# A change to a kernel

A Trainium2 kernel in raw Bass. Each change is traced through the code before it is run; then its result is given, and at the end why.

## The inputs

From the reference program:

~~~python
D_MODEL = 2048
BATCH = 1
SEQ = 256
DEPTH = 1
MIX_WIDTH = D_MODEL
GROUP_DIM = 128
CONV_WIDTH = MIX_WIDTH // 2
GM_WIDTH = MIX_WIDTH - CONV_WIDTH
CONV_GROUPS = CONV_WIDTH // GROUP_DIM
GM_HEADS = GM_WIDTH // GROUP_DIM
CONV_K = 3
CHUNK = 128
D_FF = 256 * math.ceil(8 * D_MODEL / 3 / 256)
N_MEM = 256
XA_HEADS = 4
XA_HEAD_DIM = D_MODEL // XA_HEADS
IN_COLS = 3 * CONV_WIDTH + 2 * GM_WIDTH
EPS = 1e-6
kernel_name = "hybrid_conv_gmlp_macaron_xattn"
_drawn_inputs = setup_inputs
def setup_inputs(seed: int = 0) -> dict:
    key = jax.random.key(seed)
    ks = jax.random.split(key, 32)
    f32 = jnp.float32
    def w(k, shape, fan_in):
        return jax.random.normal(k, shape, f32) * (fan_in ** -0.5)
    def gain(k, shape):
        return 1.0 + 0.1 * jax.random.normal(k, shape, f32)
    L = DEPTH
    return {
        "x": jax.random.normal(ks[0], (BATCH, SEQ, D_MODEL), f32),
        "mem": jax.random.normal(ks[1], (BATCH, N_MEM, D_MODEL), f32),
        "g_ffn1": gain(ks[2], (L, D_MODEL)),
        "w_ffn1_in": w(ks[3], (L, D_MODEL, 2 * D_FF), D_MODEL),
        "w_ffn1_out": w(ks[4], (L, D_FF, D_MODEL), D_FF),
        "g_mix": gain(ks[5], (L, D_MODEL)),
        "w_mix_in": w(ks[6], (L, D_MODEL, IN_COLS), D_MODEL),
        "conv_w": w(ks[7], (L, CONV_K, CONV_WIDTH), CONV_K),
        "conv_b": 0.01 * jax.random.normal(ks[8], (L, CONV_WIDTH), f32),
        "g_gm_v": gain(ks[9], (L, GM_WIDTH)),
        "w_spatial": w(ks[10], (L, GM_HEADS, CHUNK, CHUNK), CHUNK),
        "b_spatial": 1.0 + 0.1 * jax.random.normal(ks[11], (L, GM_HEADS, CHUNK), f32),
        "w_mix_out": w(ks[12], (L, MIX_WIDTH, D_MODEL), MIX_WIDTH),
        "g_xattn": gain(ks[13], (L, D_MODEL)),
        "g_mem": gain(ks[14], (L, D_MODEL)),
        "w_xq": w(ks[15], (L, D_MODEL, D_MODEL), D_MODEL),
        "w_xk": w(ks[16], (L, D_MODEL, D_MODEL), D_MODEL),
        "w_xv": w(ks[17], (L, D_MODEL, D_MODEL), D_MODEL),
        "w_xo": w(ks[18], (L, D_MODEL, D_MODEL), D_MODEL),
        "g_ffn2": gain(ks[19], (L, D_MODEL)),
        "w_ffn2_in": w(ks[20], (L, D_MODEL, 2 * D_FF), D_MODEL),
        "w_ffn2_out": w(ks[21], (L, D_FF, D_MODEL), D_FF),
        "g_final": gain(ks[22], (D_MODEL,)),
    }
def setup_inputs(seed=0):
    import zlib
    import numpy as np
    out = dict(_drawn_inputs(seed))
    spreads = {}
    factors = {'conv_b': 8.0, 'g_xattn': 8.0, 'g_mem': 5.592, 'g_ffn2': 7.575}
    for name, (base, spread) in spreads.items():
        noise = np.random.default_rng([zlib.crc32(name.encode()), seed]).standard_normal(out[name].shape)
        drawn = base * np.exp(spread * noise) if base else spread * noise
        out[name] = __import__('jax').numpy.asarray(drawn.astype(out[name].dtype))
    for name, factor in factors.items():
        out[name] = (out[name] * factor).astype(out[name].dtype)
    return out
~~~

## The kernel

This version passes the check below. Parts that the changes do not touch are left out, as marked.

~~~python
from contextlib import ExitStack
import concourse.bass as bass
from concourse import mybir
ALU = mybir.AluOpType
ACT = mybir.ActivationFunctionType
AX_X = mybir.AxisListType.X
F32 = mybir.dt.float32
F32R = mybir.dt.float32r
P = 128
TOK = 2
SEQ = TOK * P
Q = 32
BLK = 512
GW = 2 * BLK
SETW = 4 * BLK
RAW = 7
RING = 5
LATE = 13
EPS = 1e-6
XA_HEADS = 4
X_PARTS = ((0, 2), (2, 4), (4, 8), (8, 12), (12, 16))
def starts(steps):
    at, n = {}, 0
    for name, k in steps:
        at[name] = n
        n += k
    return at
def build(nc, x, mem, g_ffn1, w_ffn1_in, w_ffn1_out, g_mix, w_mix_in, conv_w, conv_b, g_gm_v, w_spatial, b_spatial,
          w_mix_out, g_xattn, g_mem, w_xq, w_xk, w_xv, w_xo, g_ffn2, w_ffn2_in, w_ffn2_out, g_final, out):
    D = x.shape[2]
    KD = D // P
    FF = w_ffn1_out.shape[1]
    KF = FF // P
    FG = FF // BLK
    HEADS = w_spatial.shape[1]
    HALF = GW // P
    HD = D // XA_HEADS
    DT = HD // P
    SCALE = float(HD) ** -0.5
# ... lines 40 to 45 left out
    UNITS = dict(groups)
    SET = {name: i % 2 for i, (name, _) in enumerate(groups)}
    def done(group):
        return UNIT0[group] + UNITS[group]
    pool_units = [*range(UNIT0["mix_out0"] + 1, done("mix_out1"), 2), *range(UNIT0["q0"] + 5, UNIT0["q0"] + 13, 2)]
    LOW = {}
# ... lines 52 to 55 left out
    TURN = starts([("x0", 4), ("x1", 4)] + f1 + [("ffn1_out0", 4), ("ffn1_out1", 4), ("H", 4), ("B", 4),
                  ("U", 4), ("mix_out0", 4), ("mix_out1", 4), ("q0", 4), ("q1", 4),
                  ("k0", 4), ("p0", 2), ("k1", 4), ("p1", 2), ("xo0", 4), ("xo1", 4)] + f2)
    HI = starts([("x0", 4), ("x1", 4)] + f1 + [("ffn1_out0", 4), ("ffn1_out1", 4), ("U", 4), ("mix_out0", 4),
                ("mix_out1", 4), ("q0", 4), ("q1", 4), ("k0", 4), ("p0", 2), ("k1", 4),
                ("p1", 2), ("pv0", 4), ("pv1", 4), ("xo0", 4), ("xo1", 4)] + f2)
    TAKEN = starts([("x0", 4), ("x1", 4)] + f1 + [("ffn1_out0", 4), ("ffn1_out1", 4), ("U", 4),
                   ("mix_out0", 4), ("mix_out1", 4), ("q0", 4), ("q1", 4), ("k0", 4),
                   ("p0", 2), ("k1", 4), ("p1", 2), ("pv0", 4), ("pv1", 4), ("xo0", 4), ("xo1", 4)] + f2)
    STAGED = starts([(f"ffn1_in{g}", 2) for g in range(FG)] + [(n, 2) for n in (
        "ffn1_out0", "ffn1_out1", "H", "B", "U", "mix_out0", "mix_out1", "q0", "q1", "k0", "k1", "xo0", "xo1")]
        + [(f"ffn2_in{g}", 2) for g in range(FG)] + [("ffn2_out0", 2), ("ffn2_out1", 2 * TOK)])
    SQUARED = starts([(n, 2) for n in ("x0", "x1", "ffn1_out0", "ffn1_out1", "mix_out0", "mix_out1", "mem0", "mem1",
                                       "xo0", "xo1", "ffn2_out0")] + [("ffn2_out1", 2 * TOK)])
    NORM = starts([(n, 1) for n in ("x", "ffn1", "v", "mix", "mem", "xo", "final0", "final1")])
    BASE = (nc.sbuf_base + 31) // 32 * 32
    KB = 1024
    PITCH = 256
    place = {"at": BASE}
    def lane(at, to):
        return at + (to - at) % PITCH
    def put(name, shape, dt, at=None):
        size = 4
        for s in shape[1:]:
            size *= s
        if at is None:
            at = place["at"]
            place["at"] = at + (size + 31) // 32 * 32
        return nc.alloc_sbuf_tensor_at(name, shape, dt, offset=at)
    h = put("h", [P, TOK, D], F32)
    LANE = place["at"] % PITCH
    xT_hi = put("xT_hi", [P, KD, SEQ], F32R)
    xT_lo = put("xT_lo", [P, KD, SEQ], F32R)
    loads = lane(place["at"], LANE)
    raw = put("raw", [P, RAW, GW], F32)
    w_lo = put("w_lo", [P, RAW, GW], F32R, at=loads)
    w_hi = put("w_hi", [P, RING, GW], F32R)
    stage = put("stage", [P, TOK, GW], F32)
    scratch = put("scratch", [P, GW], F32)
    ident = put("ident", [P, P], F32)
# ... lines 96 to 138 left out
    ROW = starts([(n, k) for n, _, k in vectors])
    NROWS = sum(k for _, _, k in vectors)
    def col(name, k):
        return cols[:, ROW[name] + k:ROW[name] + k + 1]
    with ExitStack() as ctx:
        def sem(name):
            return ctx.enter_context(nc.semaphore(name))
        ps = ctx.enter_context(nc.psum_tensor("ps", [P, 2 * SETW], F32))
        def bank(s, c0, n):
            return ps[:, s * SETW + c0:s * SETW + c0 + n]
        raw_loaded = [sem(f"raw_loaded{i}") for i in range(RAW)]
        hi_ready = sem("hi_ready")
        lo_ready = sem("lo_ready")
        lo_pool = sem("lo_pool")
        unit_used = sem("unit_used")
        staged = sem("staged")
        turned = sem("turned")
        hi_taken = sem("hi_taken")
        taken = sem("taken")
        silu_ready = sem("silu_ready")
        squared = sem("squared")
        ms_ready = sem("ms_ready")
        root_ready = sem("root_ready")
        rstd_ready = sem("rstd_ready")
        dve_step = sem("dve_step")
        act_step = sem("act_step")
        x_loaded = [sem(f"x_loaded{i}") for i in range(len(X_PARTS))]
        first_half = sem("first_half")
        gain_loaded = sem("gain_loaded")
        rows_loaded = sem("rows_loaded")
        gv_loaded = sem("gv_loaded")
        ws_loaded = sem("ws_loaded")
        mem_loaded = sem("mem_loaded")
        gfin_loaded = sem("gfin_loaded")
        ident_zero = sem("ident_zero")
        ident_ready = sem("ident_ready")
        ws_masked = sem("ws_masked")
        ws_turned = sem("ws_turned")
        mem_turned = sem("mem_turned")
        mem_hi = sem("mem_hi")
        mem_split = sem("mem_split")
        rows_turned = sem("rows_turned")
        cols_ready = sem("cols_ready")
        c_taken = sem("c_taken")
# ... lines 183 to 203 left out
        block = ctx.enter_context(nc.Block())
        def ffn_in_src(w, col0):
            v = w[0].rearrange("(k p) (s n) -> k p s n", p=P, s=2)
            return lambda k: v[k][:, :, bass.ds(col0, BLK)]
        def cols_src(w, col0):
            v = w[0].rearrange("(k p) n -> k p n", p=P)
            return lambda k: v[k][:, col0:col0 + GW]
        @block.sync
        def _(sp):
            def load_units(src, unit0, n, k0=0):
                for k in range(k0, n):
                    u = unit0 + k
                    dst = raw[:, u % RAW, :]
                    if len(src(k).shape) == 3:
                        dst = dst.rearrange("p (s n) -> p s n", s=2)
                    if u >= RAW:
                        sp.wait_ge(unit_used, u - RAW + 1)
                    sp.dma_start(dst, src(k)).then_inc(raw_loaded[u % RAW], 16)
            def load_ffn_in(f, w, k0=0):
                u0 = UNIT0[f"ffn{f}_in0"]
                load_units(ffn_in_src(w, 0), u0, KD, k0)
                for i in range(FG // 2):
                    for j in range(2):
                        load_units(ffn_in_src(w, i * GW + (1 + j) * BLK), i * (2 * KD) + (u0 + (1 + j) * KD), KD)
            def load_pair(name, w, n):
                for c in range(2):
                    load_units(cols_src(w, c * GW), UNIT0[f"{name}{c}"], n)
            xv = x[0].rearrange("(t p) n -> p t n", p=P)
            first = ffn_in_src(w_ffn1_in, 0)
            def load_x(i):
                part = slice(X_PARTS[i][0] * P, X_PARTS[i][1] * P)
                sp.dma_start(h[:, :, part], xv[:, :, part]).then_inc(x_loaded[i], 16)
            load_x(0)
            load_units(first, 0, 1)
            load_x(1)
            load_units(first, 0, 2, 1)
            load_x(2)
            load_units(first, 0, 4, 2)
            load_x(3)
            load_x(4)
            load_ffn_in(1, w_ffn1_in, 4)
            load_pair("ffn1_out", w_ffn1_out, KF)
            for name, c in (("C", 1), ("H", 2), ("B", 0), ("V", 4), ("U", 3)):
                load_units(cols_src(w_mix_in, c * GW), UNIT0[name], KD)
            sp.wait_ge(gated, 4)
            sp.dma_start(mem_nat[:, :, :], mem[0].rearrange("(t p) n -> p t n", p=P)).then_inc(mem_loaded, 16)
            load_pair("mix_out", w_mix_out, KD)
            load_pair("q", w_xq, KD)
            load_pair("k", w_xk, KD)
            load_pair("v", w_xv, KD)
            load_pair("xo", w_xo, KD)
            sp.wait_ge(pv_done, 8)
            sp.dma_start(g_fin[:, :], g_final.partition_broadcast(P)).then_inc(gfin_loaded, 16)
            load_ffn_in(2, w_ffn2_in)
            load_pair("ffn2_out", w_ffn2_out, KF)
            ov = out[0].rearrange("(t p) n -> p t n", p=P)
            for c in range(2):
                sp.wait_ge(out_ready[c], 1)
                sp.dma_start(ov[:, 0, c * GW:(c + 1) * GW], h[:, 0, c * GW:(c + 1) * GW]).then_inc(out_stored, 16)
            for c in (0, 1, 3, 2):
                sp.wait_ge(end_ready[c], 1)
                sp.dma_start(ov[:, 1, c * BLK:(c + 1) * BLK], h[:, 1, c * BLK:(c + 1) * BLK]).then_inc(out_stored, 16)
            sp.wait_ge(out_stored, 16 * 6)
        @block.gpsimd
        def _(pool):
            pool.memset(ident[:, :], 0.0).then_inc(ident_zero, 1)
            pool.wait_ge(ident_zero, 1)
            pool.affine_select(out=ident[:, :], in_=ident[:, :], compare_op=ALU.not_equal, fill=1.0, base=0,
                               pattern=[[-1, P]], channel_multiplier=1).then_inc(ident_ready, 1)
            pool.wait_ge(ws_loaded, 16)
            pool.affine_select(out=ws[:, :, :], in_=ws[:, :, :], compare_op=ALU.is_ge, fill=0.0, base=0,
                               pattern=[[0, HEADS], [-1, P]], channel_multiplier=1).then_inc(ws_masked, 1)
            for u in pool_units:
                pool.wait_ge(hi_ready, u + 1)
                nc.gpsimd.tensor_tensor(w_lo[:, u % RAW, :], raw[:, u % RAW, :], w_hi[:, u % RING, :].bitcast(F32),
                                        ALU.subtract).then_inc(lo_pool, 1)
        @block.scalar
        def _(act):
            def hi_units(unit0, k0, k1):
                for k in range(k0, k1):
                    u = unit0 + k
                    act.wait_ge(raw_loaded[u % RAW], 16 * (u // RAW + 1))
                    if u >= RING:
                        act.wait_ge(unit_used, u - RING + 1)
                    nc.scalar.activation(w_hi[:, u % RING, :], raw[:, u % RAW, :], ACT.Copy).then_inc(hi_ready, 1)
            def hi_scaled(dst, k0, g, s, name, b0=0, b1=4):
                for b in range(b0, b1):
                    act.wait_ge(turned, TURN[name] + b + 1)
                    for j in range(2):
                        k = 2 * b + j
                        ins = nc.scalar.activation(dst[:, k0 + k, :], bank(s, k * SEQ, SEQ), ACT.Copy, scale=col(g, k0 + k))
                    ins.then_inc(hi_taken, 1)
            def hi_mem(c, k0, k1):
                act.wait_ge(mem_turned, c + 1)
                for k in range(c * HALF + k0, c * HALF + k1):
                    nc.scalar.activation(memT_hi[:, k, :], memT_nat[:, k, :], ACT.Copy,
                                         scale=col("g_mem", k)).then_inc(mem_hi, 1)
            def hi_plain(dst, k0, s, banks, ready, first, b0=0):
                for b in range(banks):
                    act.wait_ge(ready, first + b + 1)
                    nc.scalar.activation(dst[:, bass.ds(k0 + 2 * b, 2), :].rearrange("p k t -> p (k t)"),
                                         bank(s, (b0 + b) * BLK, BLK), ACT.Copy).then_inc(hi_taken, 1)
            def squares(src, c, name):
                for t in range(TOK):
                    if SQUARED[name] + t > 0:
                        act.wait_ge(squared, SQUARED[name] + t)
                    nc.scalar.activation(scratch[:, :], src[:, t, c * GW:(c + 1) * GW], ACT.Square,
                                         accum_out=ssq[:, c, t:t + 1]).then_inc(squared, 1)
            def root(norm, n):
                act.wait_ge(ms_ready, NORM[norm] + 1)
                nc.scalar.activation(small[:, 1, 0:n], small[:, 0, 0:n], ACT.Sqrt).then_inc(root_ready, 1)
            def silu(s, used):
                act.wait_ge(unit_used, used)
                for t in range(TOK):
                    nc.scalar.activation(scratch[:, t * BLK:(t + 1) * BLK], bank(s, t * GW, BLK), ACT.Silu,
                                         scale=rstd[:, t:t + 1]).then_inc(silu_ready, 1)
            def resid(name, c, dst, g, first, half, at=8):
                hi_units(first, 0, 4)
                act.wait_ge(staged, STAGED[name] + TOK)
                squares(h, c, name)
                hi_units(first, 4, at)
                hi_scaled(dst, c * HALF, g, half, name)
            def resid_turned(name, c, dst, g, first, half):
                hi_units(first, 0, 4)
                act.wait_ge(staged, STAGED[name] + TOK)
                squares(h, c, name)
                hi_units(first, 4, 7)
                hi_scaled(dst, c * HALF, g, half, name, 0, 2)
                hi_units(first, 7, 12)
                hi_scaled(dst, c * HALF, g, half, name, 2, 4)
            def ffn_in(f, norm):
                u0 = UNIT0[f"ffn{f}_in0"]
                act.wait_ge(rstd_ready, NORM[norm] + 1)
                for i in range(FG // 2):
                    for j in range(2):
                        unit0 = i * (2 * KD) + (u0 + (1 + j) * KD)
                        hi_units(unit0, 0, 4)
                        silu(j, unit0)
                        hi_units(unit0, 4, 11)
                        hi_plain(hidT_hi, i * 8 + 4 * j, j, 2, turned, i * 4 + (TURN[f"ffn{f}_in0"] + 2 * j))
                        hi_units(unit0, 11, KD)
            def ffn_out(f):
                last = f"ffn{f}_in{FG - 1}"
                u0 = UNIT0[f"ffn{f}_out0"]
                hi_units(u0, 0, 4)
                silu(SET[last], u0)
                hi_units(u0, 4, 11)
                hi_plain(hidT_hi, 4 * (FG - 1), SET[last], 2, turned, TURN[last])
                hi_units(u0, 11, KF)
            def load_rows(name, v, k, landed):
                act.dma_start(rows[ROW[name]:ROW[name] + k, :], v.rearrange("(r c) -> r c", c=P)).then_inc(landed, 16)
            load_rows(*vectors[0], gain_loaded)
            act.wait_ge(ident_ready, 1)
            nc.scalar.activation(small[:, 3, 0:1], ident[:, 0:1], ACT.Copy)
            act.wait_ge(cols_ready, 1)
            hi_scaled(xT_hi, 0, "g_ffn1", 1, "x0", 0, 1)
            act.wait_ge(raw_loaded[0], 16)
            nc.scalar.activation(w_hi[:, 0, 0:BLK], raw[:, 0, 0:BLK], ACT.Copy).then_inc(first_half, 1)
            nc.scalar.activation(w_hi[:, 0, BLK:GW], raw[:, 0, BLK:GW], ACT.Copy).then_inc(hi_ready, 1)
            hi_units(0, 1, 2)
            hi_scaled(xT_hi, 0, "g_ffn1", 1, "x0", 1, 2)
            hi_units(0, 2, 3)
            hi_units(0, 3, 4)
            hi_scaled(xT_hi, 0, "g_ffn1", 1, "x0", 2, 4)
            hi_units(0, 4, 6)
            hi_scaled(xT_hi, HALF, "g_ffn1", 1, "x1", 0, 2)
            hi_units(0, 6, 8)
            hi_scaled(xT_hi, HALF, "g_ffn1", 1, "x1", 2, 4)
            hi_units(0, 8, 9)
            squares(h, 0, "x0")
            for k, (v0, v1) in ((9, (1, 3)), (10, (3, 5)), (11, (5, len(vectors)))):
                hi_units(0, k, k + 1)
                for v in vectors[v0:v1]:
                    load_rows(*v, rows_loaded)
            hi_units(0, 12, 13)
            squares(h, 1, "x1")
            root("x", TOK)
            hi_units(0, 13, KD)
            act.dma_start(ws[:, :, :], w_spatial[0].rearrange("h t s -> t h s")).then_inc(ws_loaded, 16)
            act.dma_start(g_v[:, :], g_gm_v[0].partition_broadcast(P)).then_inc(gv_loaded, 16)
            ffn_in(1, "x")
            ffn_out(1)
            u = UNIT0["ffn1_out1"]
            resid("ffn1_out0", 0, xT_hi, "g_mix", u, SET["ffn1_out0"], LATE)
            hi_units(u, LATE, KF)
            u = UNIT0["C"]
            resid_turned("ffn1_out1", 1, xT_hi, "g_mix", u, SET["ffn1_out1"])
            hi_units(u, 12, 14)
            root("ffn1", TOK)
            hi_units(u, 14, KD)
            u = UNIT0["H"]
            hi_units(u, 0, 4)
            act.wait_ge(unit_used, done("C"))
            act.wait_ge(rstd_ready, NORM["ffn1"] + 1)
            for t in range(TOK):
                nc.scalar.activation(c_buf[:, t, :], bank(SET["C"], t * GW, GW), ACT.Copy,
                                     scale=rstd[:, t:t + 1]).then_inc(c_taken, 1)
            hi_units(u, 4, KD)
            u = UNIT0["B"]
            hi_units(u, 0, LATE)
            for b in range(4):
                act.wait_ge(turned, TURN["H"] + b + 1)
                nc.scalar.activation(zT[:, 2 * b:2 * b + 2, :].rearrange("p k t -> p (k t)"), bank(SET["H"], b * BLK, BLK),
                                     ACT.Copy)
                for k in (2 * b, 2 * b + 1):
                    nc.scalar.activation(convT[:, k, :], bank(SET["H"], k * SEQ, SEQ), ACT.Identity,
                                         scale=col("conv_w", 2 * HALF + k), bias=col("conv_b", k)).then_inc(z_taken, 1)
            hi_units(u, LATE, KD)
            u = UNIT0["V"]
            hi_units(u, 0, LATE + 1)
            act.wait_ge(yc_product, 1)
            nc.scalar.activation(yT_hi[:, 0:HALF, :], convT[:, :, :], ACT.Copy).then_inc(yc_hi, 1)
            hi_units(u, LATE + 1, KD)
            u = UNIT0["U"]
            hi_units(u, 0, 4)
            act.wait_ge(unit_used, done("V"))
            for t in range(TOK):
                nc.scalar.activation(v_buf[:, t, :], bank(SET["V"], t * GW, GW), ACT.Copy,
                                     scale=rstd[:, t:t + 1]).then_inc(act_step, 1)
            act.wait_ge(act_step, TOK)
            act.wait_ge(staged, STAGED["H"] + TOK)
# ... lines 425 to 428 left out
            for hd in range(HEADS):
                if hd % 2 == 0:
                    act.wait_ge(gated, hd // 2 + 1)
                nc.scalar.activation(sg[:, :, hd * P:(hd + 1) * P],
                                     bank(SET["V"], hd * SEQ, SEQ).rearrange("p (t c) -> p t c", t=TOK), ACT.Identity,
                                     bias=col("b_spatial", hd)).then_inc(sg_ready, 1)
            hi_units(u, 14, KD)
            u = UNIT0["mix_out0"]
# ... lines 437 to 513 left out
            def end_square(n):
                act.wait_ge(staged, STAGED["ffn2_out1"] + n + 1)
                act.wait_ge(squared, SQUARED["ffn2_out1"] + n)
                nc.scalar.activation(scratch[:, 0:BLK], h[:, n // 2, GW + n % 2 * BLK:GW + (n % 2 + 1) * BLK], ACT.Square,
                                     accum_out=ssq_end[:, n // 2, n % 2:n % 2 + 1]).then_inc(squared, 1)
# ... lines 519 to 533 left out
        def _(dve):
            steps = [0]
            def chain(ins):
                ins.then_inc(dve_step, 1)
                steps[0] += 1
                dve.wait_ge(dve_step, steps[0])
            def lo_units(unit0, k0, k1):
                for k in range(k0, k1):
                    u = unit0 + k
                    if u in pool_units:
                        continue
                    dve.wait_ge(hi_ready, u + 1)
                    nc.vector.tensor_tensor(w_lo[:, u % RAW, :], raw[:, u % RAW, :], w_hi[:, u % RING, :].bitcast(F32),
                                            ALU.subtract).then_inc(lo_ready, 1)
            def lo_scaled(dst, hi, k0, g, s, name, b0=0, b1=4):
                for b in range(b0, b1):
                    dve.wait_ge(hi_taken, HI[name] + b + 1)
                    for j in range(2):
                        k = 2 * b + j
                        ins = nc.vector.scalar_tensor_tensor(out=dst[:, k0 + k, :], in0=bank(s, k * SEQ, SEQ),
                                                             scalar=col(g, k0 + k), in1=hi[:, k0 + k, :].bitcast(F32),
                                                             op0=ALU.mult, op1=ALU.subtract)
                    ins.then_inc(taken, 1)
            def lo_plain(dst, hi, k0, s, banks, first, b0=0):
                for b in range(banks):
                    dve.wait_ge(hi_taken, first + b + 1)
                    nc.vector.tensor_tensor(dst[:, bass.ds(k0 + 2 * b, 2), :].rearrange("p k t -> p (k t)"),
                                            bank(s, (b0 + b) * BLK, BLK),
                                            hi[:, bass.ds(k0 + 2 * b, 2), :].rearrange("p k t -> p (k t)").bitcast(F32),
                                            ALU.subtract).then_inc(taken, 1)
            def norm(name, total, count, res):
                ms, rt, inv, t = (small[:, i, 0:res.shape[1]] for i in range(4))
                if isinstance(total, tuple):
                    chain(nc.vector.tensor_tensor(t, total[0], total[1], ALU.add))
                    total = t
                nc.vector.tensor_scalar(ms, total, 1.0 / count, EPS, ALU.mult, ALU.add).then_inc(ms_ready, 1)
                dve.wait_ge(root_ready, NORM[name] + 1)
                chain(nc.vector.reciprocal(inv, rt))
                chain(nc.vector.tensor_tensor(t, inv, inv, ALU.mult))
                chain(nc.vector.tensor_tensor(t, t, ms, ALU.mult))
                chain(nc.vector.tensor_scalar(t, t, -0.5, 1.5, ALU.mult, ALU.add))
                nc.vector.tensor_tensor(res, inv, t, ALU.mult).then_inc(rstd_ready, 1)
                dve.wait_ge(rstd_ready, NORM[name] + 1)
            def add_resid(name, c, coef):
                dve.wait_ge(unit_used, done(name))
                for t in range(TOK):
                    hs = h[:, t, c * GW:(c + 1) * GW]
                    nc.vector.scalar_tensor_tensor(out=hs, in0=bank(SET[name], t * GW, GW), scalar=coef, in1=hs,
                                                   op0=ALU.mult, op1=ALU.add).then_inc(staged, 1)
            def resid(name, c, coef, g, first, by_dve=False):
                lo_units(first, 0, 4)
                add_resid(name, c, coef)
                if by_dve:
                    turn_between(name, h[:, :, c * GW:(c + 1) * GW], first)
                else:
                    lo_units(first, 4, 8)
                lo_scaled(xT_lo, xT_hi, c * HALF, g, SET[name], name)
            def turn_blocks(src, s, tiles, n0, n1, tile0=0):
                dst = bank(s, tile0 * SEQ, tiles * SEQ).rearrange("p (k t b) -> p t k b", t=TOK, b=P)
                src = src.rearrange("p t (k c) -> p t k c", c=P)
                for n in range(n0, n1):
                    q, j = n // 4, n % 4
                    ins = nc.vector.transpose(dst[j * Q:(j + 1) * Q, :, :, q * Q:(q + 1) * Q],
                                              src[q * Q:(q + 1) * Q, :, :, j * Q:(j + 1) * Q])
                    if n == 15:
                        ins.then_inc(turned, tiles // 2)
            def turn_sbuf(dst, src, landed, n0, n1):
                dst = dst.rearrange("p k (t b) -> p t k b", t=TOK)
                src = src.rearrange("p t (k c) -> p t k c", c=P)
                for n in range(n0, n1):
                    q, j = n // 4, n % 4
                    ins = nc.vector.transpose(dst[j * Q:(j + 1) * Q, :, :, q * Q:(q + 1) * Q],
                                              src[q * Q:(q + 1) * Q, :, :, j * Q:(j + 1) * Q])
                    if n == 15:
                        ins.then_inc(landed, 1)
            def turn_mem(c, u, k0, i0, i1):
                for i in range(i0, i1):
                    turn_sbuf(memT_nat[:, c * HALF:(c + 1) * HALF, :], mem_nat[:, :, c * GW:(c + 1) * GW], mem_turned,
                              2 * i, 2 * i + 2)
                    lo_units(u, k0 + i - i0, k0 + i - i0 + 1)
            def lo_mem(c, k0, k1):
                for k in range(c * HALF + k0, c * HALF + k1):
                    dve.wait_ge(mem_hi, k + 1)
                    nc.vector.scalar_tensor_tensor(out=memT_lo[:, k, :], in0=memT_nat[:, k, :], scalar=col("g_mem", k),
                                                   in1=memT_hi[:, k, :].bitcast(F32), op0=ALU.mult,
                                                   op1=ALU.subtract).then_inc(mem_split, 1)
# ... lines 620 to 638 left out
            def turn_between(name, src, u):
                lo_units(u, 4, 5)
                dve.wait_ge(staged, STAGED[name] + TOK)
                for i in range(8):
                    turn_blocks(src, SET[name], HALF, 2 * i, 2 * i + 2)
                    lo_units(u, 5 + i, 6 + i)
            def gate(s, silus):
                for t in range(TOK):
                    dve.wait_ge(silu_ready, silus + t + 1)
                    nc.vector.scalar_tensor_tensor(out=stage[:, t, 0:BLK], in0=bank(s, t * GW + BLK, BLK),
                                                   scalar=rstd[:, t:t + 1], in1=scratch[:, t * BLK:(t + 1) * BLK],
                                                   op0=ALU.mult, op1=ALU.mult).then_inc(staged, 1)
# ... lines 651 to 666 left out
            def ffn_out(f):
# ... lines 668 to 673 left out
                for q in range(4):
                    turn_blocks(stage[:, :, 0:BLK], SET[last], BLK // P, 4 * q, 4 * q + 4)
                    lo_units(u0, 5 + q, 6 + q)
                lo_units(u0, 9, 11)
                lo_plain(hidT_lo, hidT_hi, 4 * (FG - 1), SET[last], 2, HI[last])
                lo_units(u0, 11, KF)
            def scaled(name, scale):
                dve.wait_ge(unit_used, done(name))
                for t in range(TOK):
                    nc.vector.tensor_scalar(stage[:, t, :], bank(SET[name], t * GW, GW), scale[:, t:t + 1], None,
                                            ALU.mult).then_inc(staged, 1)
            halves = (ssq[:, 0, :], ssq[:, 1, :])
            dve.wait_ge(rows_turned, 1)
            nc.vector.tensor_copy(cols[:, 0:KD], bank(0, 0, KD)).then_inc(cols_ready, 1)
            dve.wait_ge(cols_ready, 1)
            lo_scaled(xT_lo, xT_hi, 0, "g_ffn1", 1, "x0", 0, 1)
            dve.wait_ge(first_half, 1)
            lo_units(0, 0, 2)
            lo_scaled(xT_lo, xT_hi, 0, "g_ffn1", 1, "x0", 1, 2)
            lo_units(0, 2, 4)
            lo_scaled(xT_lo, xT_hi, 0, "g_ffn1", 1, "x0", 2, 4)
            lo_units(0, 4, 6)
            lo_scaled(xT_lo, xT_hi, HALF, "g_ffn1", 1, "x1", 0, 2)
            lo_units(0, 6, 8)
            lo_scaled(xT_lo, xT_hi, HALF, "g_ffn1", 1, "x1", 2, 4)
            lo_units(0, 8, 12)
            lo_units(0, 12, 13)
            dve.wait_ge(squared, SQUARED["x1"] + 2)
            norm("x", halves, D, rstd[:, :])
            lo_units(0, 13, 14)
            lo_units(0, 14, KD)
            dve.wait_ge(rows_turned, 2)
            nc.vector.tensor_copy(cols[:, KD:NROWS], bank(1, KD, NROWS - KD)).then_inc(cols_ready, 1)
            dve.wait_ge(cols_ready, 2)
            ffn_in(1)
            ffn_out(1)
            u = UNIT0["ffn1_out1"]
            resid("ffn1_out0", 0, 0.5, "g_mix", u, by_dve=True)
            lo_units(u, LATE, KF)
            u = UNIT0["C"]
            resid_turned("ffn1_out1", 1, 0.5, "g_mix", u)
# ... lines 715 to 720 left out
            for n in range(16):
# ... lines 722 to 724 left out
                if n % 4 == 3:
                    lo_units(u, 4 + q, 5 + q)
            ins.then_inc(ws_turned, 1)
            lo_units(u, 8, KD)
            u = UNIT0["B"]
            lo_units(u, 0, 4)
            dve.wait_ge(unit_used, done("H"))
            for t in range(TOK):
                dve.wait_ge(c_taken, t + 1)
# ... lines 734 to 749 left out
            cv = convT[:, :, :].rearrange("p k t -> p (k t)")
            dve.wait_ge(turned, TURN["B"] + 4)
            nc.vector.tensor_tensor(cv, cv, bank(SET["B"], 0, SETW), ALU.mult).then_inc(yc_product, 1)
            lo_units(u, LATE, LATE + 2)
# ... lines 754 to 898 left out
            def end_add(n):
                hs = h[:, n // 2, GW + n % 2 * BLK:GW + (n % 2 + 1) * BLK]
                dve.wait_ge(last_block, n + 1)
                nc.vector.scalar_tensor_tensor(out=hs, in0=bank(SET["ffn2_out1"], n * BLK, BLK), scalar=0.5, in1=hs,
                                               op0=ALU.mult, op1=ALU.add).then_inc(staged, 1)
            def end_gain(n):
                dve.wait_ge(staged, STAGED["ffn2_out1"] + n + 1)
                nc.vector.tensor_tensor(stage[:, n // 2, n % 2 * BLK:(n % 2 + 1) * BLK],
                                        h[:, n // 2, GW + n % 2 * BLK:GW + (n % 2 + 1) * BLK],
                                        g_fin[:, GW + n % 2 * BLK:GW + (n % 2 + 1) * BLK], ALU.mult).then_inc(gained, 1)
            def end_part(t):
                dve.wait_ge(squared, SQUARED["ffn2_out1"] + 2 * t + 1)
                chain(nc.vector.scalar_tensor_tensor(out=ms_part[:, t:t + 1], in0=ssq_end[:, t, 0:1], scalar=1.0 / D,
                                                     in1=ms_part[:, t:t + 1], op0=ALU.mult, op1=ALU.add))
            ms, rt, inv, r = (small[:, i, 0:1] for i in range(4))
            def end_mean(t):
                dve.wait_ge(squared, SQUARED["ffn2_out1"] + 2 * t + 2)
                nc.vector.scalar_tensor_tensor(out=ms, in0=ssq_end[:, t, 1:2], scalar=1.0 / D, in1=ms_part[:, t:t + 1],
                                               op0=ALU.mult, op1=ALU.add).then_inc(ms_ready, 1)
            def end_rstd(t):
                dve.wait_ge(root_ready, NORM[f"final{t}"] + 1)
                chain(nc.vector.reciprocal(inv, rt))
                chain(nc.vector.scalar_tensor_tensor(out=r, in0=inv, scalar=ms, in1=inv, op0=ALU.mult, op1=ALU.mult))
                chain(nc.vector.tensor_scalar(r, r, -0.5, 1.5, ALU.mult, ALU.add))
                nc.vector.tensor_tensor(rstd[:, t:t + 1], inv, r, ALU.mult).then_inc(rstd_ready, 1)
                dve.wait_ge(rstd_ready, NORM[f"final{t}"] + 1)
# ... lines 925 to 943 left out
        def _(pe):
# ... lines 945 to 962 left out
            def turn(src, s, k1, k0=0):
                for k in range(k0, k1):
                    for t in range(TOK):
                        ins = nc.tensor.transpose(bank(s, k * SEQ + t * P, P), src(k, t), ident[:, :])
                    if k % 2 == 1:
                        ins.then_inc(turned, 1)
            def from_half(a, c):
                return lambda k, t: a[:, t, c * GW + k * P:c * GW + (k + 1) * P]
            def group(name, T_hi, T_lo, k0, k1, only=None):
                mul_units(UNIT0[name], UNITS[name], k0, k1, T_hi, T_lo, SET[name], only)
            def mul_split(out, lhs, rhs, first, last):
                for n, (a, b) in enumerate(((0, 0), (0, 1), (1, 0))):
                    ins = nc.tensor.matmul(out, lhs[a], rhs[b], start=first and n == 0, stop=last and n == 2)
                return ins
            def ffn_in(f):
                u0 = UNIT0[f"ffn{f}_in0"]
                for i in range(FG // 2):
                    for j in range(2):
                        unit0 = i * (2 * KD) + (u0 + (1 + j) * KD)
                        s = (1 + j) % 2
                        if j == 0:
                            pe.wait_ge(taken, i * 4 + TAKEN[f"ffn{f}_in0"])
                        else:
                            pe.wait_ge(taken, i * 4 + (TAKEN[f"ffn{f}_in0"] + 2))
                        mul_units(unit0, KD, 0, KD, xT_hi, xT_lo, s)
            def ffn_out(f):
                last = f"ffn{f}_in{FG - 1}"
                a, b = f"ffn{f}_out0", f"ffn{f}_out1"
                pe.wait_ge(taken, TAKEN[last])
                group(a, hidT_hi, hidT_lo, 0, KF - 4)
                pe.wait_ge(taken, TAKEN[last] + 2)
                group(a, hidT_hi, hidT_lo, KF - 4, KF)
                if f == 1:
# ... lines 996 to 1004 left out
            def warm(n):
                for _ in range(n):
                    nc.tensor.transpose(bank(0, BLK, P), ident[:, :], ident[:, :])
            def first_pass(k, xs, ws_, blocks):
                for b in blocks:
                    for t in range(TOK):
                        ins = nc.tensor.matmul(bank(0, t * GW + b * BLK, BLK), xs[:, k, t * P:(t + 1) * P],
                                               ws_[:, k % RING, b * BLK:(b + 1) * BLK],
                                               start=(k == 0 and xs is xT_hi and ws_ is w_hi), stop=False)
                return ins
            assert SET["ffn1_in0"] == 0
            pe.wait_ge(ident_ready, 1)
            warm(6)
            pe.wait_ge(gain_loaded, 16)
            nc.tensor.transpose(bank(0, 0, KD), rows[0:KD, :], ident[0:KD, 0:KD]).then_inc(rows_turned, 1)
            warm(4)
            pe.wait_ge(x_loaded[0], 16)
            turn(from_half(h, 0), 1, 2, 0)
            warm(8)
            pe.wait_ge(cols_ready, 1)
            pe.wait_ge(hi_taken, HI["x0"] + 1)
            for k in range(2):
                if k == 0:
                    pe.wait_ge(first_half, 1)
                    first_pass(k, xT_hi, w_hi, (0,))
                    pe.wait_ge(hi_ready, 1)
                    first_pass(k, xT_hi, w_hi, (1,))
                else:
                    pe.wait_ge(hi_ready, 2)
                    first_pass(k, xT_hi, w_hi, (0, 1))
                pe.wait_ge(taken, TAKEN["x0"] + 1)
                first_pass(k, xT_lo, w_hi, (0, 1))
                pe.wait_ge(x_loaded[k + 1], 16)
                turn(from_half(h, 0), 1, X_PARTS[k + 1][1], X_PARTS[k + 1][0])
                pe.wait_ge(lo_ready, k + 1)
                first_pass(k, xT_hi, w_lo, (0, 1)).then_inc(unit_used, 1)
            pe.wait_ge(taken, TAKEN["x0"] + 2)
            group("ffn1_in0", xT_hi, xT_lo, 2, 4)
            for q in range(2):
                pe.wait_ge(x_loaded[3 + q], 16)
                pe.wait_ge(taken, TAKEN["x0"] + 3 + q)
                turn(from_half(h, 1), 1, 4 * q + 4, 4 * q)
                group("ffn1_in0", xT_hi, xT_lo, 4 + 2 * q, 6 + 2 * q)
            for q in range(2):
                pe.wait_ge(taken, TAKEN["x1"] + 2 * q + 2)
                group("ffn1_in0", xT_hi, xT_lo, 8 + 2 * q, 10 + 2 * q)
            group("ffn1_in0", xT_hi, xT_lo, 12, 14)
            pe.wait_ge(rows_loaded, 16 * (len(vectors) - 1))
            nc.tensor.transpose(bank(1, 0, NROWS), rows[0:NROWS, :], ident[0:NROWS, 0:NROWS]).then_inc(rows_turned, 1)
            group("ffn1_in0", xT_hi, xT_lo, 14, KD)
            pe.wait_ge(cols_ready, 2)
            ffn_in(1)
            ffn_out(1)
            pe.wait_ge(taken, TAKEN["ffn1_out0"] + 4)
            group("C", xT_hi, xT_lo, 0, 8)
            pe.wait_ge(taken, TAKEN["ffn1_out1"] + 2)
            group("C", xT_hi, xT_lo, 8, 12)
            pe.wait_ge(taken, TAKEN["ffn1_out1"] + 4)
            group("C", xT_hi, xT_lo, 12, KD)
            group("H", xT_hi, xT_lo, 0, KD)
            pe.wait_ge(c_taken, TOK)
# ... lines 1066 to 1072 left out
            for hd in range(HEADS):
                ins = nc.tensor.matmul(bank(SET["V"], hd * SEQ, SEQ), wsT[:, hd, :], v_buf[:, :, hd * P:(hd + 1) * P],
                                       start=True, stop=True)
                if hd % 2 == 1:
                    ins.then_inc(gated, 1)
            group("U", xT_hi, xT_lo, 10, KD)
            pe.wait_ge(sg_ready, HEADS)
            pe.wait_ge(yc_ready, 1)
            group("mix_out0", yT_hi, yT_lo, 0, 4)
            group("mix_out0", yT_hi, yT_lo, 4, 8)
            pe.wait_ge(taken, TAKEN["U"] + 2)
            group("mix_out0", yT_hi, yT_lo, 8, 12)
            pe.wait_ge(taken, TAKEN["U"] + 4)
            group("mix_out0", yT_hi, yT_lo, 12, KD)
            pe.wait_ge(taken, TAKEN["U"] + 4)
            group("mix_out1", yT_hi, yT_lo, 0, KD)
            pe.wait_ge(taken, TAKEN["mix_out0"] + 4)
            group("q0", xT_hi, xT_lo, 0, 8)
            pe.wait_ge(taken, TAKEN["mix_out1"] + 2)
            group("q0", xT_hi, xT_lo, 8, 12)
            pe.wait_ge(taken, TAKEN["mix_out1"] + 4)
            group("q0", xT_hi, xT_lo, 12, KD)
            def scores(pair):
                pe.wait_ge(taken, TAKEN[f"k{pair}"] + 4)
                for j in range(4):
                    for d in range(DT):
                        k = pair * HALF + (j // 2) * DT + d
                        tok = slice((j % 2) * P, (j % 2 + 1) * P)
                        ins = mul_split(bank(SET[f"k{pair}"], j * SEQ, SEQ), (qT_hi[:, k, tok], qT_lo[:, k, tok]),
                                        (kT_hi[:, k, :], kT_lo[:, k, :]), d == 0, d == DT - 1)
                ins.then_inc(scored, 1)
            def turn_probs(pair):
                pe.wait_ge(probs_ready, pair + 1)
                for hd in range(2):
                    for m in range(2):
                        for t in range(TOK):
                            at = (hd * 2 + t) * SEQ + m * P
                            ins = nc.tensor.transpose(bank(SET[f"k{pair}"], GW + (hd * 2 + m) * SEQ + t * P, P),
                                                      scratch[:, at:at + P], ident[:, :])
                    ins.then_inc(turned, 1)
            def attend(pair):
                pe.wait_ge(v_split, TOK * (pair + 1))
                pe.wait_ge(taken, TAKEN[f"p{pair}"] + 2)
                for d in range(2 * DT):
                    for m in range(2):
                        dc = slice(d * P, (d + 1) * P)
                        tile = 4 * pair + 2 * (d // DT) + m
                        ins = mul_split(bank(SET[f"v{pair}"], d * SEQ, SEQ), (v_hi[:, m, dc], v_lo[:, m, dc]),
                                        (pT_hi[:, tile, :], pT_lo[:, tile, :]), m == 0, m == 1)
                    if d % 2 == 1:
                        ins.then_inc(pv_done, 1)
# ... lines 1124 to 1155 left out
_INS = ["x", "mem", "g_ffn1", "w_ffn1_in", "w_ffn1_out", "g_mix", "w_mix_in", "conv_w", "conv_b", "g_gm_v", "w_spatial",
        "b_spatial", "w_mix_out", "g_xattn", "g_mem", "w_xq", "w_xk", "w_xv", "w_xo", "g_ffn2", "w_ffn2_in",
        "w_ffn2_out", "g_final"]
def kernel(**inputs):
# ... lines 1160 to 1164 left out
    for name in _INS:
        a = np.ascontiguousarray(inputs[name])
        arrays[f"in_{name}"] = a
        args.append(nc.dram_tensor(f"in_{name}", a.shape, mybir.dt.from_np(a.dtype), kind="ExternalInput").ap())
    shape = arrays["in_x"].shape
    args.append(nc.dram_tensor("out_0", shape, F32, kind="ExternalOutput").ap())
# ... lines 1171 to 1174 left out
~~~

## The check

Each version is built for the chip and then run in the instruction-level simulator with its race detector on. The run must end, and the outputs must be finite and agree with the reference within bounds. A version can fail by a data race, a semaphore race, a deadlock, NaN or inf, wrong values, a read of memory that it has not written, or a refusal by the build. The simulator fills memory that was never written with NaN and refuses most reads of bytes that still belong to an earlier tile. The race detector takes semaphore waits and drains, with what follows from them, as order. Queue order serves between TensorE's matmuls and transposes, except in the row-tile case below; on another engine it does not order a compute instruction's write after an earlier compute instruction's read, whatever the distance. It also counts as data races, when nothing orders them, two engines on one PSUM bank and 32-partition quadrant, reads included; two matmuls from different row tiles of one tiling mode into one bank and quadrant; and two Pool instructions in which different Q7 cores both read or both write the same 16 partitions, the cores being counted from each operand's start partition. A wait on an engine's compute instruction covers its earlier compute instructions. Most reads of SBUF or PSUM bytes last written under another tensor's name are refused, padding included.

## Change 1, to the kernel above

~~~diff
--- before.py
+++ after.py
@@ -163,7 +163,10 @@
         dve_step = sem("dve_step")
         act_step = sem("act_step")
         x_loaded = [sem(f"x_loaded{i}") for i in range(len(X_PARTS))]
+        half_loaded = sem("half_loaded")
         first_half = sem("first_half")
+        tile_hi = sem("tile_hi")
+        tile_lo = sem("tile_lo")
         gain_loaded = sem("gain_loaded")
         rows_loaded = sem("rows_loaded")
         gv_loaded = sem("gv_loaded")
@@ -234,8 +237,7 @@
                 part = slice(X_PARTS[i][0] * P, X_PARTS[i][1] * P)
                 sp.dma_start(h[:, :, part], xv[:, :, part]).then_inc(x_loaded[i], 16)
             load_x(0)
-            load_units(first, 0, 1)
-            load_x(1)
+            sp.dma_start(raw[:, 0, BLK:GW], first(0)[:, 1, :]).then_inc(raw_loaded[0], 16)
             load_units(first, 0, 2, 1)
             load_x(2)
             load_units(first, 0, 4, 2)
@@ -353,13 +355,19 @@
             def load_rows(name, v, k, landed):
                 act.dma_start(rows[ROW[name]:ROW[name] + k, :], v.rearrange("(r c) -> r c", c=P)).then_inc(landed, 16)
             load_rows(*vectors[0], gain_loaded)
+            act.dma_start(raw[:, 0, 0:BLK], ffn_in_src(w_ffn1_in, 0)(0)[:, 0, :]).then_inc(half_loaded, 16)
+            part = slice(X_PARTS[1][0] * P, X_PARTS[1][1] * P)
+            act.dma_start(h[:, :, part], x[0].rearrange("(t p) n -> p t n", p=P)[:, :, part]).then_inc(x_loaded[1], 16)
             act.wait_ge(ident_ready, 1)
             nc.scalar.activation(small[:, 3, 0:1], ident[:, 0:1], ACT.Copy)
+            act.wait_ge(half_loaded, 16)
+            nc.scalar.activation(w_hi[:, 0, 0:BLK], raw[:, 0, 0:BLK], ACT.Copy).then_inc(first_half, 1)
             act.wait_ge(cols_ready, 1)
-            hi_scaled(xT_hi, 0, "g_ffn1", 1, "x0", 0, 1)
+            act.wait_ge(turned, TURN["x0"] + 1)
+            nc.scalar.activation(xT_hi[:, 0, :], bank(1, 0, SEQ), ACT.Copy, scale=col("g_ffn1", 0)).then_inc(tile_hi, 1)
             act.wait_ge(raw_loaded[0], 16)
-            nc.scalar.activation(w_hi[:, 0, 0:BLK], raw[:, 0, 0:BLK], ACT.Copy).then_inc(first_half, 1)
             nc.scalar.activation(w_hi[:, 0, BLK:GW], raw[:, 0, BLK:GW], ACT.Copy).then_inc(hi_ready, 1)
+            nc.scalar.activation(xT_hi[:, 1, :], bank(1, 7 * SEQ, SEQ), ACT.Copy, scale=col("g_ffn1", 1)).then_inc(hi_taken, 1)
             hi_units(0, 1, 2)
             hi_scaled(xT_hi, 0, "g_ffn1", 1, "x0", 1, 2)
             hi_units(0, 2, 3)
@@ -367,14 +375,13 @@
             hi_scaled(xT_hi, 0, "g_ffn1", 1, "x0", 2, 4)
             hi_units(0, 4, 6)
             hi_scaled(xT_hi, HALF, "g_ffn1", 1, "x1", 0, 2)
-            hi_units(0, 6, 8)
-            hi_scaled(xT_hi, HALF, "g_ffn1", 1, "x1", 2, 4)
-            hi_units(0, 8, 9)
+            hi_units(0, 6, 9)
             squares(h, 0, "x0")
             for k, (v0, v1) in ((9, (1, 3)), (10, (3, 5)), (11, (5, len(vectors)))):
                 hi_units(0, k, k + 1)
                 for v in vectors[v0:v1]:
                     load_rows(*v, rows_loaded)
+            hi_scaled(xT_hi, HALF, "g_ffn1", 1, "x1", 2, 4)
             hi_units(0, 12, 13)
             squares(h, 1, "x1")
             root("x", TOK)
@@ -686,17 +693,30 @@
             dve.wait_ge(rows_turned, 1)
             nc.vector.tensor_copy(cols[:, 0:KD], bank(0, 0, KD)).then_inc(cols_ready, 1)
             dve.wait_ge(cols_ready, 1)
-            lo_scaled(xT_lo, xT_hi, 0, "g_ffn1", 1, "x0", 0, 1)
+            dve.wait_ge(tile_hi, 1)
+            nc.vector.scalar_tensor_tensor(out=xT_lo[:, 0, :], in0=bank(1, 0, SEQ), scalar=col("g_ffn1", 0),
+                                           in1=xT_hi[:, 0, :].bitcast(F32), op0=ALU.mult,
+                                           op1=ALU.subtract).then_inc(tile_lo, 1)
             dve.wait_ge(first_half, 1)
-            lo_units(0, 0, 2)
+            lo_units(0, 0, 1)
+            dve.wait_ge(hi_taken, HI["x0"] + 1)
+            nc.vector.scalar_tensor_tensor(out=xT_lo[:, 1, :], in0=bank(1, 7 * SEQ, SEQ), scalar=col("g_ffn1", 1),
+                                           in1=xT_hi[:, 1, :].bitcast(F32), op0=ALU.mult,
+                                           op1=ALU.subtract).then_inc(taken, 1)
+            lo_units(0, 1, 2)
             lo_scaled(xT_lo, xT_hi, 0, "g_ffn1", 1, "x0", 1, 2)
             lo_units(0, 2, 4)
             lo_scaled(xT_lo, xT_hi, 0, "g_ffn1", 1, "x0", 2, 4)
             lo_units(0, 4, 6)
             lo_scaled(xT_lo, xT_hi, HALF, "g_ffn1", 1, "x1", 0, 2)
-            lo_units(0, 6, 8)
+            lo_units(0, 6, 7)
+            dve.wait_ge(x_loaded[4], 16)
+            dve.wait_ge(turned, TURN["x1"] + 2)
+            for q in range(4):
+                turn_blocks(h[:, :, 12 * P:D], 1, 4, 4 * q, 4 * q + 4, 4)
+                lo_units(0, 7 + q, 8 + q)
+            lo_units(0, 11, 12)
             lo_scaled(xT_lo, xT_hi, HALF, "g_ffn1", 1, "x1", 2, 4)
-            lo_units(0, 8, 12)
             lo_units(0, 12, 13)
             dve.wait_ge(squared, SQUARED["x1"] + 2)
             norm("x", halves, D, rstd[:, :])
@@ -1019,35 +1039,44 @@
             nc.tensor.transpose(bank(0, 0, KD), rows[0:KD, :], ident[0:KD, 0:KD]).then_inc(rows_turned, 1)
             warm(4)
             pe.wait_ge(x_loaded[0], 16)
-            turn(from_half(h, 0), 1, 2, 0)
+            for k, at in ((0, 0), (1, 7 * SEQ)):
+                for t in range(TOK):
+                    ins = nc.tensor.transpose(bank(1, at + t * P, P), h[:, t, k * P:(k + 1) * P], ident[:, :])
+            ins.then_inc(turned, 1)
             warm(8)
-            pe.wait_ge(cols_ready, 1)
+            pe.wait_ge(first_half, 1)
+            pe.wait_ge(tile_hi, 1)
+            first_pass(0, xT_hi, w_hi, (0,))
+            pe.wait_ge(tile_lo, 1)
+            first_pass(0, xT_lo, w_hi, (0,))
+            pe.wait_ge(hi_ready, 1)
+            first_pass(0, xT_hi, w_hi, (1,))
+            first_pass(0, xT_lo, w_hi, (1,))
+            pe.wait_ge(lo_ready, 1)
+            first_pass(0, xT_hi, w_lo, (0, 1)).then_inc(unit_used, 1)
             pe.wait_ge(hi_taken, HI["x0"] + 1)
-            for k in range(2):
-                if k == 0:
-                    pe.wait_ge(first_half, 1)
-                    first_pass(k, xT_hi, w_hi, (0,))
-                    pe.wait_ge(hi_ready, 1)
-                    first_pass(k, xT_hi, w_hi, (1,))
-                else:
-                    pe.wait_ge(hi_ready, 2)
-                    first_pass(k, xT_hi, w_hi, (0, 1))
-                pe.wait_ge(taken, TAKEN["x0"] + 1)
-                first_pass(k, xT_lo, w_hi, (0, 1))
-                pe.wait_ge(x_loaded[k + 1], 16)
-                turn(from_half(h, 0), 1, X_PARTS[k + 1][1], X_PARTS[k + 1][0])
-                pe.wait_ge(lo_ready, k + 1)
-                first_pass(k, xT_hi, w_lo, (0, 1)).then_inc(unit_used, 1)
+            pe.wait_ge(hi_ready, 2)
+            first_pass(1, xT_hi, w_hi, (0, 1))
+            pe.wait_ge(taken, TAKEN["x0"] + 1)
+            first_pass(1, xT_lo, w_hi, (0, 1))
+            pe.wait_ge(x_loaded[1], 16)
+            turn(from_half(h, 0), 1, X_PARTS[1][1], X_PARTS[1][0])
+            pe.wait_ge(lo_ready, 2)
+            first_pass(1, xT_hi, w_lo, (0, 1)).then_inc(unit_used, 1)
             pe.wait_ge(taken, TAKEN["x0"] + 2)
-            group("ffn1_in0", xT_hi, xT_lo, 2, 4)
-            for q in range(2):
-                pe.wait_ge(x_loaded[3 + q], 16)
-                pe.wait_ge(taken, TAKEN["x0"] + 3 + q)
-                turn(from_half(h, 1), 1, 4 * q + 4, 4 * q)
-                group("ffn1_in0", xT_hi, xT_lo, 4 + 2 * q, 6 + 2 * q)
-            for q in range(2):
-                pe.wait_ge(taken, TAKEN["x1"] + 2 * q + 2)
-                group("ffn1_in0", xT_hi, xT_lo, 8 + 2 * q, 10 + 2 * q)
+            group("ffn1_in0", xT_hi, xT_lo, 2, 3)
+            pe.wait_ge(x_loaded[2], 16)
+            turn(from_half(h, 0), 1, X_PARTS[2][1], X_PARTS[2][0])
+            group("ffn1_in0", xT_hi, xT_lo, 3, 4)
+            pe.wait_ge(taken, TAKEN["x0"] + 3)
+            group("ffn1_in0", xT_hi, xT_lo, 4, 5)
+            pe.wait_ge(x_loaded[3], 16)
+            pe.wait_ge(taken, TAKEN["x0"] + 4)
+            turn(from_half(h, 1), 1, 4, 0)
+            group("ffn1_in0", xT_hi, xT_lo, 5, 8)
+            pe.wait_ge(taken, TAKEN["x1"] + 2)
+            group("ffn1_in0", xT_hi, xT_lo, 8, 12)
+            pe.wait_ge(taken, TAKEN["x1"] + 4)
             group("ffn1_in0", xT_hi, xT_lo, 12, 14)
             pe.wait_ge(rows_loaded, 16 * (len(vectors) - 1))
             nc.tensor.transpose(bank(1, 0, NROWS), rows[0:NROWS, :], ident[0:NROWS, 0:NROWS]).then_inc(rows_turned, 1)
~~~

### Trace

1. The hunks, in order.
- Semaphores: adds `half_loaded`, `tile_hi`, `tile_lo`.
- SP: loads only `raw[:, 0, BLK:GW]` on `raw_loaded[0]`; `load_x(1)` leaves SP.
- ACT start: issues the DMAs of `raw[:, 0, 0:BLK]` (`half_loaded`) and x part 1; reads tile 0 at `bank(1, 0, SEQ)` (`tile_hi`) and tile 1 at `bank(1, 7 * SEQ, SEQ)` (`hi_taken`).
- ACT later: `hi_scaled(... "x1", 2, 4)` moves behind unit 11.
- DVE: tiles 0 and 1 split (`tile_lo`, `taken`); `turn_blocks` transposes `h[:, :, 12 * P:D]` into set 1.
- PE: tile 1 goes to column 7·SEQ; `cols_ready` wait removed; passes and turns reordered; the last turn is removed.

2. Layout. SETW = 2048, SEQ = 256, a bank is 512 fp32 columns. Set 1 is banks 4 to 7; slot k lies in bank 4 + k // 2. Tile 0 is in bank 4; tile 1 at columns 1792..2047 is in bank 7. `warm` writes `bank(0, BLK, P)`, bank 1.

3. Weight unit 0. Is each half landed before it is read? ACT reads `0:BLK` after `half_loaded` 16 and `BLK:GW` after `raw_loaded[0]` 16. `raw_loaded[0]` still gets one 16 for unit 0, so unit 7 expects 16·2 = 32 as before. DVE `lo_units(0, 0, 1)` reads the whole slot after `hi_ready` 1, which ACT raises after both waits. SP reloads slot 0 at u = 7 after `unit_used` 1, which follows `lo_ready` 1. Both new DMAs are plain fp32 copies on the ACT queue, which is HWDGE.

4. The removed `pe.wait_ge(cols_ready, 1)`. Can `first_pass` overwrite bank 0 while DVE copies `cols` out of it? PE now waits `tile_hi` 1, and ACT issues that activation after `act.wait_ge(cols_ready, 1)`. The order is carried through.

5. Banks 4 and 7 at the start.
- PE's four transposes end with `turned` 1; ACT waits `TURN["x0"] + 1` = 1 before both reads.
- DVE reads bank 4 after `tile_hi` 1. ACT may then be reading bank 7, another bank, which is the purpose of the move.
- DVE reads bank 7 after `hi_taken` 1.
- PE next writes set 1 in `turn(... 4, 2)`, slots 2 and 3, bank 5, after `taken` 1 and `x_loaded[1]`. `turned` becomes 2.
- `xT_lo[:, 0]` is read by PE after `tile_lo` 1, `xT_hi[:, 1]` after `hi_taken` 1, `xT_lo[:, 1]` after `taken` 1.

6. Accumulation flags. `start` holds for k = 0, `xT_hi`, `w_hi`. Block 0 writes banks 0 and 2 with start, then the `xT_lo` pass adds. Block 1 starts banks 1 and 3. Each output is one whole bank, so no start clears another group's bits, by the zero-region rule of the Trainium skill, "PSUM — Partial Sum Buffer". All three products occur for both blocks at k = 0 and k = 1.

7. PE turns of x0 and x1.
- `turn(... 8, 4)` writes banks 6 and 7 after `taken` 2, which covers DVE's read of bank 7 and, through `hi_taken`, ACT's. `turned` goes to 3 and 4.
- Group k = 2, 3 needs tiles 2, 3: `taken` 2. Group k = 4 needs `taken` 3. Groups 5..7 follow `taken` 4.
- `turn(from_half(h, 1), 1, 4, 0)` rewrites banks 4 and 5 after `taken` 4 and `x_loaded[3]`; `turned` goes to 5 and 6.
- Groups 8..11 wait `taken` 6; groups 12, 13 wait `taken` 8.
The body of `mul_units` is left out and is not traced.

8. DVE `turn_blocks(h[:, :, 12 * P:D], 1, 4, ..., 4)`.
- dst is `bank(1, 1024, 1024)`, banks 6 and 7, slots 4..7; src is 512 columns, tiles 12..15. Both are 32 × 2 × 4 × 32 per instruction. `hi_scaled` with k0 = 8, b = 2, 3 reads slots 4..7 into tiles 12..15. The mapping agrees, and the fp32 PSUM write is a 4-byte write.
- Write after read on DVE itself: DVE read banks 6, 7 in `lo_scaled(... "x0", 2, 4)`, raising `taken` to 4. Queue order does not count here. `dve.wait_ge(turned, TURN["x1"] + 2)` = 6 waits on PE's turn, which was issued after `taken` 4. That closes it, and ACT's reads with it.
- Is `turned` a semaphore race with two writers? DVE adds 4 // 2 = 2 at n = 15 only after seeing 6, so 7 and 8 come from DVE alone. The total is 8, as `TURN` assumes.
- Meanwhile ACT touches banks 4, 5 only and PE writes set 0. ACT reads banks 6, 7 after `turned` 7 and 8; DVE's own reads follow `hi_taken` 7 and 8.

9. Deadlock in units 6..12. ACT unit u needs `unit_used` u − 4.
- Units 6, 7, 8 need PE units 1, 2, 3, done early.
- Unit 9 needs PE unit 4 (`taken` 3); unit 10 needs unit 5; unit 11 needs unit 6, which needs DVE's low part of unit 6, issued before the transposes.
- DVE: q = 0..2 wait `hi_ready` 8, 9, 10; the q = 3 transposes raise `turned` to 8; then `hi_ready` 11 and 12. ACT finishes unit 11 before it waits `turned` 7.
- ACT unit 12 needs PE unit 7, whose low part comes at q = 0.
Every wait can be met.

10. x loads against ACT's squares. This is the list of waits that went with the moved block.
- `squares(h, 0, "x0")` reads columns 0..1023, parts 0, 1, 2. ACT has seen `turned` 6, behind PE's waits on `x_loaded[0..3]`. The move of `hi_scaled` past it costs only `x_loaded[4]`, which this read does not need.
- `squares(h, 1, "x1")` reads columns 1024..2047, parts 3 and 4. PE no longer waits `x_loaded[4]`. ACT waits `turned` 8 just before, raised by DVE after `dve.wait_ge(x_loaded[4], 16)`.
- x part 1, now loaded from ACT, raises `x_loaded[1]` once, and PE waits on it.

11. The later rows transpose into `bank(1, 0, NROWS)` follows `taken` 8, after all reads of set 1. PE's `ffn_in(1)` writes set 1 behind the same wait. `hi_taken` and `taken` each still reach 8 over x0 and x1. The new `w_hi[:, 0, 0:BLK]` copy follows the `small` copy on ACT and shares no bytes with it. Three semaphores are added; lines 183 to 203 are left out, so the total is not formed.

12. Weighing. No unordered access, unmet wait or wrong index was found in the printed lines. The riskiest new access is the DVE transpose into banks 6 and 7 after DVE's and ACT's reads of x0 tiles there, closed by `dve.wait_ge(turned, TURN["x1"] + 2)`. Next is ACT's read of part 4, closed through `turned` 8. The remaining risk lies in `mul_units`. The forecast is a pass.

Verdict before the run: it passes the check (chance of passing: 85 in 100).

### Result

The version passed the check.

## Why change 1 passed

A near version failed with a data race:

~~~text
PsumBankConflict: PSUM bank conflict (core 0): DVE READ(ps) and the earlier Activation READ(ps) both use PSUM bank 4, partitions 0-31, and nothing orders them: the earlier instruction is Activation instruction #8 and engine DVE is only synchronized with Activation instructions through #6.
Prior Instruction I-1709 : ACT Activation out=[dt.float32r@xT_hi_50_set+256:[[4096, 128], [1, 256]]] in=[dt.float32@ps_set+2304:[[4096, 128], [1, 256]], 0, dt.float32@cols_59_set+1:[[128, 128], [1, 1]], 0] func=ActivationFunctionType.Copy  update:S[hi_taken]++1
[cut]
~~~

From that version to this one:

~~~diff
--- before.py
+++ after.py
@@ -368,5 +368,5 @@
             act.wait_ge(raw_loaded[0], 16)
             nc.scalar.activation(w_hi[:, 0, BLK:GW], raw[:, 0, BLK:GW], ACT.Copy).then_inc(hi_ready, 1)
-            nc.scalar.activation(xT_hi[:, 1, :], bank(1, SEQ, SEQ), ACT.Copy, scale=col("g_ffn1", 1)).then_inc(hi_taken, 1)
+            nc.scalar.activation(xT_hi[:, 1, :], bank(1, 7 * SEQ, SEQ), ACT.Copy, scale=col("g_ffn1", 1)).then_inc(hi_taken, 1)
             hi_units(0, 1, 2)
             hi_scaled(xT_hi, 0, "g_ffn1", 1, "x0", 1, 2)
@@ -701,5 +701,5 @@
             lo_units(0, 0, 1)
             dve.wait_ge(hi_taken, HI["x0"] + 1)
-            nc.vector.scalar_tensor_tensor(out=xT_lo[:, 1, :], in0=bank(1, SEQ, SEQ), scalar=col("g_ffn1", 1),
+            nc.vector.scalar_tensor_tensor(out=xT_lo[:, 1, :], in0=bank(1, 7 * SEQ, SEQ), scalar=col("g_ffn1", 1),
                                            in1=xT_hi[:, 1, :].bitcast(F32), op0=ALU.mult,
                                            op1=ALU.subtract).then_inc(taken, 1)
@@ -1040,5 +1040,8 @@
             warm(4)
             pe.wait_ge(x_loaded[0], 16)
-            turn(from_half(h, 0), 1, 2, 0)
+            for k, at in ((0, 0), (1, 7 * SEQ)):
+                for t in range(TOK):
+                    ins = nc.tensor.transpose(bank(1, at + t * P, P), h[:, t, k * P:(k + 1) * P], ident[:, :])
+            ins.then_inc(turned, 1)
             warm(8)
             pe.wait_ge(first_half, 1)
~~~

The weakest point is the split of tiles 0 and 1. DVE reads `bank(1, 0, SEQ)` after `dve.wait_ge(tile_hi, 1)` alone, while ACT goes on to read tile 1. The Trainium skill, "PSUM — Partial Sum Buffer", gives the rule, and the message agrees: two engines on one bank and quadrant collide, reads and disjoint columns included.

The near version kept tile 1 at `bank(1, SEQ, SEQ)`, column 2048 + 256 = 2304, the `ps_set+2304` of I-1709, in bank 4. DVE was synchronized through ACT instruction #6 only, and that read is #8. The DVE side is cut from the message; it is likely the `xT_lo[:, 0, :]` instruction. In the kernel before the change both tiles shared bank 4 safely, because `lo_scaled` waited on `hi_taken`, raised after both ACT reads.

Here PE writes tile 1 at `7 * SEQ`, column 2048 + 1792 = 3840, bank 7, so the two reads fall in different banks. DVE reads bank 7 only after `dve.wait_ge(hi_taken, HI["x0"] + 1)`. PE rewrites bank 7 in the `X_PARTS[2]` turn, behind `pe.wait_ge(taken, TAKEN["x0"] + 2)`; its earlier wait for `TAKEN["x0"] + 1` already follows DVE's read of bank 7. The pass is a simulator result and settles nothing about the chip.

The trace in hindsight. Step 5 decided it: DVE in bank 4 after `tile_hi`, ACT in bank 7, "the purpose of the move". Step 12 ranked the DVE transposes as riskiest, while the near run failed at the bank 4 pair, which step 12 does not list. Steps 7 and 9 rested on the left-out `mul_units` for its waits and its `unit_used` increments, and step 11 could not form the semaphore total. The pass settles both doubts for the build and the simulator.

To carry over. When a change lets one engine start on a PSUM tile earlier through a finer semaphore, compute the bank of that tile and the bank of the other engine's next PSUM accesses, reads included. If a tile is moved to another bank to separate them, find the wait before that bank's next writer.
